# A change to a kernel

A Trainium2 kernel in raw Bass. Each change is traced through the code before it is run; then its result is given, and at the end why.

## The inputs

From the reference program:

~~~python
D_MODEL = 1024
BATCH = 1
SEQ = 512
DEPTH = 2
CHUNK = 64
RMS_EPS = 1e-6
S5_WIDTH = 512
S5_GROUP_CH = 16
S5_GROUPS = S5_WIDTH // S5_GROUP_CH
S5_STATE = 64
ML_HEADS = 4
ML_HEAD_DIM = 128
ML_WIDTH = ML_HEADS * ML_HEAD_DIM
ML_CONV = 4
AB_IN = S5_WIDTH + 3 * ML_WIDTH
AB_OUT = S5_WIDTH + ML_WIDTH
SWA_Q_HEADS = 16
SWA_KV_HEADS = 2
SWA_GROUP = SWA_Q_HEADS // SWA_KV_HEADS
SWA_HEAD_DIM = 64
SWA_WINDOW = 128
SWA_WIN_CHUNKS = SWA_WINDOW // CHUNK
SWA_QKV = (SWA_Q_HEADS + 2 * SWA_KV_HEADS) * SWA_HEAD_DIM
N_REL_BUCKETS = 32
REL_MAX_DIST = 128
D_FF = 2816
FFN_CONV = 3
N_EVEN = (DEPTH + 1) // 2
N_ODD = DEPTH // 2
kernel_name = 'hybrid_s5_mlstm_swa_convffn'
~~~

The reference program's inputs, by name, type and shape:

~~~text
x: float32 [1, 512, 1024]
rel_bias: float32 [32, 16]
norm_mix_g: float32 [2, 1024]
norm_ffn_g: float32 [2, 1024]
norm_final_g: float32 [1024]
ffn_w_up: float32 [2, 1024, 5632]
ffn_conv_w: float32 [2, 3, 2816]
ffn_conv_b: float32 [2, 2816]
ffn_w_down: float32 [2, 2816, 1024]
ab_w_in: float32 [1, 1024, 2048]
s5_log_dt: float32 [1, 32]
s5_a_re: float32 [1, 32, 64]
s5_a_im: float32 [1, 32, 64]
s5_b_re: float32 [1, 32, 64, 16]
s5_b_im: float32 [1, 32, 64, 16]
s5_c_re: float32 [1, 32, 16, 64]
s5_c_im: float32 [1, 32, 16, 64]
s5_d: float32 [1, 512]
s5_w_glu: float32 [1, 512, 512]
ml_conv_w: float32 [1, 4, 512]
ml_conv_b: float32 [1, 512]
ml_w_q: float32 [1, 4, 128, 128]
ml_w_k: float32 [1, 4, 128, 128]
ml_w_gates: float32 [1, 1536, 8]
ml_b_gates: float32 [1, 8]
ml_norm_g: float32 [1, 512]
ab_w_out: float32 [1, 1024, 1024]
swa_w_qkv: float32 [1, 1024, 1280]
swa_b_qkv: float32 [1, 1280]
swa_sinks: float32 [1, 16]
swa_w_o: float32 [1, 1024, 1024]
~~~

## The kernel

This version passes the check below. Parts that the changes do not touch are left out, as marked.

~~~python
from contextlib import ExitStack
import numpy as np
import concourse.bass as bass
from concourse import mybir
P = 128
SEQ = 512
DM = 1024
KB = DM // P
D_FF = 2816
FJ = D_FF // P
HEADS = 4
SB = SEQ // P
GROUPS, GCH, STATE = 32, 16, 64
PAIRS = GROUPS // 2
CH = P // GCH
NCH = SEQ // CH
SUP = 8
HALF_CH = NCH // 2
# ... lines 19 to 44 left out
RAWS, RING = 2, 4
# ... lines 46 to 69 left out
class Steps:
    def __init__(self, sem):
        self.sem, self.n, self.i, self.per = sem, 0, None, 0
    def up(self, ins):
        ins.then_inc(self.sem, 1)
        self.n += 1
# ... lines 76 to 82 left out
def build(nc, wstream, xT, params, bc, consts, band, outT, u_scratch):
# ... lines 84 to 86 left out
    def sem(name):
        return ctx.enter_context(nc.semaphore(name))
    top = [nc.sbuf_base + (-nc.sbuf_base) % 64]
    def at(name, shape, offset, dt=f32):
        return nc.alloc_sbuf_tensor_at(name, shape, dt, offset=offset)
# ... lines 92 to 97 left out
    raw = sb("raw", [P, RAWS, 8 * P])
    whi = sb("whi", [P, RING, 8 * P], f32r)
# ... lines 100 to 104 left out
    ident, later = con[:, 0, :], con[:, 1, :]
# ... lines 106 to 111 left out
    sum_hi, sum_lo = (at(n, [P, SEQ], sq_at + k, f32r) for n, k in (("sum_hi", 0), ("sum_lo", 2048)))
    ssum_at = top[0]
# ... lines 114 to 119 left out
    def cols(name, parts=P):
        o, n = COLS[name]
        return prm[0:parts, o:o + n]
    base = top[0]
    end = nc.sbuf_usable_end
    def plan(*items, start=base):
        o, out = start, []
        for name, shape, dt in items:
            out.append(at(name, shape, o, dt))
            o += size(shape)
        assert o <= end, (items[0][0], o - end)
        return out
    h_at = end - size([P, KB, SEQ]) - (end - size([P, KB, SEQ])) % 64
    h = at("h", [P, KB, SEQ], h_at)
    ahi, alo, gpad, cbuf, sbuf, vbuf, abuf = plan(
# ... lines 135 to 137 left out
    F2 = [P, PAIRS, P]
    F4 = [P, 2, PAIRS, P]
    (ff, gg, qT, kT, uc, uperm, xchi, xclo, sigo, xs, ksb) = plan(
# ... lines 141 to 143 left out
        ("xs", [P, 2, PAIRS, NCH], f32), ("ksb", [P, GROUPS, GCH], f32))
# ... lines 145 to 149 left out
    toep = at("toep", [P, CH, GROUPS, GCH], gg_at)
    gtmp = at("gtmp", [P, 2, PAIRS, GCH], base)
    gsig = at("gsig", [P, 4, SEQ], base)
    xin = at("xin", [P, KB, SEQ], m1_at)
    m1re = at("m1re", F2, xc_at)
    m1im = at("m1im", F2, xc_at + 8192)
    ga = at("ga", [P, 4, SEQ], m1_at)
    ysb = at("ysb", [P, 2, CH, 8, GCH], m1_at + 8192)
    vT = at("vT", [P, HEADS, SEQ], v_at)
    hb = at("hb", [P, 2, SEQ], v_at)
    otok = at("otok", [P, 2, SB, P], v_at + 4096)
    vtok = at("vtok", [P, HEADS, SB, P + 1], xc_at)
    past_v = xc_at + size([P, HEADS, SB, P + 1])
    yaf = at("yaf", [P, 4, SEQ], xc_at)
    lfs = at("lf", [32 + HEADS, SEQ], past_v)
    f_rows = slice(32, 32 + HEADS)
    lf = lfs[f_rows, :]
    arow = at("arow", [HEADS, SEQ], xc_at + 8192 + 4096)
# ... lines 168 to 181 stand in the diff
    uprod = at("uprod", [P, 2, PAIRS, HALF_CH], gg_at + 4096)
    xr = at("xr", [P, 2, 2, PAIRS, HALF_CH], gg_at + 8192)
    kt = at("kt", [P, SEQ], tail + 4096)
    dmask = at("dmask", [P, SEQ], pt_at)
    skipb = at("skipb", [GCH, SEQ], ssum_at - 2048)
    rtmp = at("rtmp", [P, 2, 2, PAIRS, GCH], tail + 4096 + 2112)
    fre, fim = ff[:, 0, :, :], ff[:, 1, :, :]
    gre, gim = gg[:, 0, :, :], gg[:, 1, :, :]
    (aq, akd, avT, vwin, bandsb, sbuf2, pbuf, ptb, ohi, olo, st) = plan(
        ("aq", [P, 8, SEQ], f32), ("akd", [P, 2, WIN + SEQ], f32), ("avT", [P, WIN + SEQ], f32),
        ("vwin", [P, NC, P], f32), ("bandsb", [P, QH, P], f32), ("sbuf2", [P, 2, 4, KW], f32),
        ("pbuf", [P, 4, 4, KW], f32), ("ptb", [P, 2, SEQ], f32), ("ohi", [P, 8, SEQ], f32r),
        ("olo", [P, 8, SEQ], f32r), ("st", [P, 4, 3, 4], f32))
    assert base + 5 * 16384 + 4096 <= h_at
    outb = at("outb", [P, KB, SEQ], xn_at)
# ... lines 197 to 203 stand in the diff
    params_in, con_in, bc_in, band_in = sem("params_in"), sem("con_in"), sem("bc_in"), sem("band_in")
    x_in = [sem(f"x_in{k}") for k in range(KB)]
    consts_set = sem("consts_set")
    pads_set = sem("pads_set")
    sq_done, acc_done = sem("sq_done"), sem("acc_done")
# ... lines 209 to 226 left out
    absf_done, expf_done, lnf_done, rows_done, sum_rows, floor_cols = (sem(n) for n in (
        "absf_done", "expf_done", "lnf_done", "rows_done", "sum_rows", "floor_cols"))
# ... lines 229 to 239 left out
    g0_done, g_mid, q_done, q_evac, k_evac, f_done = (sem(n) for n in (
        "g0_done", "g_mid", "q_done", "q_evac", "k_evac", "f_done"))
    kt_copied, kt_ready = sem("kt_copied"), sem("kt_ready")
    c_negated, f_last = sem("c_negated"), sem("f_last")
# ... lines 244 to 250 stand in the diff
    kdup_in = sem("kdup_in")
    qkv_done, vwin_ready, vwin_copied = sem("qkv_done"), sem("vwin_ready"), sem("vwin_copied")
    asc_ready, asc_read, asc_done, aexp_done, anorm_done, apt_ready, apt_copied, ao_ready = (sem(n) for n in (
        "asc_ready", "asc_read", "asc_done", "aexp_done", "anorm_done", "apt_ready", "apt_copied", "ao_ready"))
# ... lines 255 to 274 left out
    def _(sp):
        pairs_of = wstream[0:T_END - 1].rearrange("(r s) p f -> r s p f", s=RAWS)
        sp.dma_start(prm[:, 0:NFIRST], params[:, 0:NFIRST]).then_inc(gain_in, 16)
        for k in range(KB):
            sp.dma_start(xin[:, k, :], xT[:, k, :]).then_inc(x_in[k], 16)
            if k < 4:
                part = slice(512 * (k % 2), 512 * (k % 2) + 512)
                sp.dma_start(raw[:, k // 2, part], wstream[k // 2][:, part]).then_inc(
                    raw_in[k // 2] if k % 2 else half_in[k // 2], 16)
            if k == 4:
                sp.dma_start(prm[:, NFIRST:NCOL], params[:, NFIRST:NCOL]).then_inc(params_in, 16)
        for t in (2, 3):
            for k in range(2):
                part = slice(512 * k, 512 * k + 512)
                if k:
                    sp.wait_ge(lo_done, t - 1)
                else:
                    sp.wait_ge(half_lo, t - 1)
                sp.dma_start(raw[:, t % RAWS, part], wstream[t][:, part]).then_inc(
                    raw_in[t % RAWS] if k else half_in[t], 16)
        sp.dma_start(con[:, :, :], consts).then_inc(con_in, 16)
        def load(t, s, need):
            sp.wait_ge(lo_done, need)
            sp.dma_start(raw[:, s, :], wstream[t]).then_inc(raw_in[s], 16)
        def loads(t0, t1):
            with sp.Fori(t0 // 2, t1 // 2) as r:
                need0, need1 = sp.snap(r * 2 - 1), sp.snap(r * 2)
                sp.wait_ge(lo_done, need0)
                sp.dma_start(raw[:, 0, :], pairs_of[r, 0]).then_inc(raw_in[0], 16)
                sp.wait_ge(lo_done, need1)
                sp.dma_start(raw[:, 1, :], pairs_of[r, 1]).then_inc(raw_in[1], 16)
        sp.dma_start(bcp[:, :, :], bc).then_inc(bc_in, 16)
        for t in range(4, 9):
            load(t, t % RAWS, t - 1)
# ... lines 309 to 351 left out
    def _(pool):
        steps = Steps(pool_step)
        G = nc.gpsimd
        def do(ins):
            steps.up(ins)
        def settle():
            pool.wait_ge(pool_step, steps.value())
        G.memset(ones[:, :], 1.0)
        G.memset(prm[:, NCOL:NCOL + 1], EPS)
        G.memset(mean_w, 1.0 / DM).then_inc(consts_set, 1)
        G.memset(xpad[:, 0:3], 0.0)
        G.memset(cdiag[:, :, :, :, :], 0.0)
        G.memset(xs[:, :, :, 0:1], 0.0).then_inc(pads_set, 1)
# ... lines 365 to 367 left out
        def add_square(n, m):
            pool.wait_ge(sq_done, n + 1)
            if m == 0:
                pool.wait_ge(mean_done, n // KB)
                G.tensor_copy(ssum[:, :], sq[:, m % 2, :]).then_inc(acc_done, 1)
            else:
                pool.wait_ge(acc_done, n)
                G.tensor_tensor(ssum[:, :], ssum[:, :], sq[:, m % 2, :], ALU.add).then_inc(acc_done, 1)
        pool.wait_ge(gain_in, 16)
# ... lines 377 to 400 left out
        G.tensor_tensor(den, Tt[:, 0, pole], Tt[:, 1, pole], ALU.add).then_inc(lam_sq, 1)
# ... lines 402 to 443 left out
        def wide(ap):
            return ap.unsqueeze(1).unsqueeze(3).to_broadcast([P, 2, PAIRS, GCH])
        def g_step(s, src, br, bi, last=None):
# ... lines 447 to 449 left out
            tt(gg[:, 0, :, s * GCH:(s + 1) * GCH], T5[:, 0], U5[:, 1], ALU.subtract)
            ins = G.tensor_tensor(gg[:, 1, :, s * GCH:(s + 1) * GCH], T5[:, 1], U5[:, 0], ALU.add)
            steps.up(ins) if last is None else ins.then_inc(last, 1)
# ... lines 453 to 456 left out
        Tq, Uq = (ptmp[:, k:k + 2, 0:8 * PAIRS].rearrange("p r (a b) -> p r a b", b=2 * PAIRS) for k in (0, 2))
        pool.wait_ge(g0_done, 1)
        settle()
        for n in (1, 2, 4):
            q_re, q_im = (qq[:, r, n - 1, :].unsqueeze(1).unsqueeze(1).to_broadcast([P, 2, n, 2 * PAIRS])
                          for r in range(2))
            tt(Tq[:, :, 0:n, :], qq[:, :, 0:n, :], q_re, ALU.mult)
            tt(Uq[:, :, 0:n, :], qq[:, :, 0:n, :], q_im, ALU.mult)
            settle()
            tt(qq[:, 0, n:2 * n, :], Tq[:, 0, 0:n, :], Uq[:, 1, 0:n, :], ALU.subtract)
            ins = G.tensor_tensor(qq[:, 1, n:2 * n, :], Tq[:, 1, 0:n, :], Uq[:, 0, 0:n, :], ALU.add)
            ins.then_inc(q_done, 1) if n == 4 else steps.up(ins)
# ... lines 469 to 472 left out
        for s in range(5, CH):
            g_step(s, gg[:, :, :, 0:GCH], qq[:, 0, s - 1, pole], qq[:, 1, s - 1, pole], g_built)
            pool.wait_ge(g_built, s - 4)
            settle()
        Z, Tz, Uz, radii = qq[:, :, CH - 1, turning], Tt[:, :, turning], Uu[:, :, turning], C[:, 0, turning]
# ... lines 478 to 483 left out
        tt(turn[:, :, :, 0], Z, both(Uz[:, 0, :]), ALU.mult)
        settle()
        tt(Tz, turn[:, :, :, 0], qq[:, :, CH - 1, pole], ALU.mult)
        settle()
        G.tensor_tensor(radii, Tz[:, 0, :], Tz[:, 1, :], ALU.add).then_inc(radius_done, 1)
        n = 1
        while n < HALF_CH:
            Tn, Un = (ptmp[:, k:k + 2, 0:n * PAIRS].rearrange("p r (a b) -> p r a b", b=n) for k in (0, 2))
            t_re, t_im = (turn[:, r:r + 1, :, n - 1:n].to_broadcast([P, 2, PAIRS, n]) for r in range(2))
            tt(Tn, turn[:, :, :, 0:n], t_re, ALU.mult)
            tt(Un, turn[:, :, :, 0:n], t_im, ALU.mult)
            settle()
            tt(turn[:, 0, :, n:2 * n], Tn[:, 0], Un[:, 1], ALU.subtract)
            tt(turn[:, 1, :, n:2 * n], Tn[:, 1], Un[:, 0], ALU.add)
# ... lines 498 to 501 left out
        tt(jump, turn[:, :, :, HALF_CH - 1], both(radii), ALU.mult)
        CC = bcp[:, 2:4, :].rearrange("p r (a b) -> p r a b", b=GCH)
# ... lines 504 to 506 left out
        for s in range(5, CH):
            tt(T5, CC, wide(qq[:, 0, s, pole]), ALU.mult)
            tt(U5, CC, wide(qq[:, 1, s, pole]), ALU.mult)
            settle()
            slot = slice(s * GCH, (s + 1) * GCH)
            tt(ff[:, 0, :, slot], T5[:, 0], U5[:, 1], ALU.add)
# ... lines 513 to 519 stand in the diff
                        cols("ddiag", GCH).unsqueeze(2).to_broadcast([GCH, GROUPS, GCH]),
                        ALU.mult).then_inc(skip_set, 1)
        def turned_by(dst, src, back, after_sum=0):
            tt(tprod[:, :, :, :], src, turn[:, 0:1, :, :].to_broadcast([P, 2, PAIRS, HALF_CH]), ALU.mult)
            if after_sum:
                pool.wait_ge(hms_added, after_sum)
            tt(uprod[:, :, :, :], src, turn[:, 1:2, :, :].to_broadcast([P, 2, PAIRS, HALF_CH]), ALU.mult)
            settle()
            tt(dst[:, 0], tprod[:, 0], uprod[:, 1], ALU.add if back else ALU.subtract)
            return G.tensor_tensor(dst[:, 1], tprod[:, 1], uprod[:, 0], ALU.subtract if back else ALU.add)
        part = [xs[:, :, :, HALF_CH * b:HALF_CH * (b + 1)] for b in range(2)]
# ... lines 531 to 533 left out
        for b in range(2):
            turned_by(xr[:, b], part[b], True).then_inc(turned, 1)
            pool.wait_ge(turned, b + 1)
            settle()
        end, head = xr[:, 0, :, :, HALF_CH - 1], xr[:, 1, :, :, 0]
        pool.wait_ge(turned_scan, 2)
        product(end, jump[:, 0, :], jump[:, 1, :], Tz, Uz)
        tt(Tz[:, 0, :], Tz[:, 0, :], Uz[:, 1, :], ALU.subtract)
        tt(Tz[:, 1, :], Tz[:, 1, :], Uz[:, 0, :], ALU.add)
        settle()
        G.tensor_tensor(head, head, Tz, ALU.add).then_inc(carry_done, 1)
        for b in range(2):
# ... lines 546 to 548 left out
            turned_by(part[b], xr[:, b], False, after_sum=b).then_inc(scan_done, 1)
            pool.wait_ge(scan_done, b + 1)
            settle()
        G.memset(toep[:, 6:8, :, :], 0.0).then_inc(toep_clear, 1)
        G.memset(toep[:, 0:4, :, :], 0.0).then_inc(toep_clear, 1)
        for hd in range(HEADS - 1):
            pool.wait_ge(ybhi_done, hd + 1)
            G.tensor_tensor(xlo[:, 4 + hd, :], hb[:, hd % 2, :], xhi[:, 4 + hd, :].bitcast(f32),
                            ALU.subtract).then_inc(yb_done, 1)
        sum_squares(1)
        sum_squares(2)
        for w in range(2 * NC):
            p4 = pbuf[:, w % 4, :, 0:KW - 1]
            pool.wait_ge(asum_inv, w + 1)
            G.tensor_tensor(p4, p4, st[:, w % 4, 2, :].unsqueeze(2).to_broadcast([P, 4, P]),
# ... lines 564 to 568 left out
    def _(act):
        steps = Steps(act_step)
        A = nc.scalar.activation
        def split_hi(t, i=0, per=0):
            act.wait_ge(raw_in[t % RAWS], i * (8 * per) + 16 * (t // RAWS + 1))
            if t >= RING:
                wait_tile_used(act, (t - RING, i, per) if per else t - RING)
            A(whi[:, t % RING, :], raw[:, t % RAWS, :], ACT.Copy).then_inc(hi_done, 1)
# ... lines 577 to 593 left out
        def row_sum_hi(n):
            act.wait_ge(acc_done, KB * (n + 1))
            A(sum_hi[:, :], ssum[:, :], ACT.Copy).then_inc(sum_high, 1)
# ... lines 597 to 607 left out
        act.preload_act_table_set("natural_log_exp_and_others")
        act.wait_ge(gain_in, 16)
        A(sm[:, 39, :], cols("ldt"), ACT.Exp).then_inc(dt_done, 1)
        for k in range(KB):
            act.wait_ge(x_in[k], 16)
# ... lines 613 to 619 stand in the diff
        split_hi(RING)
        row_factor(0)
        act.wait_ge(bc_in, 16)
        A(bcp[:, 3, :], bcp[:, 3, :], ACT.Copy, scale=-1.0).then_inc(c_negated, 1)
        for t in range(1, 10):
            split_hi(t + RING)
            if 5 <= t < 9:
# ... lines 627 to 630 left out
                A(xcf[:, :], bank[7][:, :], ACT.Silu).then_inc(xcf_done, 1)
                act.wait_ge(xcf_done, m + 1)
                A(xchi[:, m, :], xcf[:, :], ACT.Copy).then_inc(xchi_done, 1)
        act.wait_ge(c_negated, 1)
        act.wait_ge(pads_set, 1)
        for f in range(2):
            r = slice(STATE * f, STATE * f + STATE)
            A(cdiag[r, :, :, f, :], bcp[r, 2:4, :].rearrange("p r (j i) -> p r j i", i=GCH),
              ACT.Copy).then_inc(cdiag_set, 1)
        split_hi(T_QK + 2)
        for hd in range(HEADS):
            act.wait_ge(qk_ready, hd + 1)
            A(qT[:, hd, :], bank[QK_BANK[hd]][:, :], ACT.Copy).then_inc(q_evac, 1)
        split_hi(T_QK + 3)
        for hd in range(HEADS):
            act.wait_ge(qk_ready, HEADS + hd + 1)
            A(kT[:, hd, :], bank[QK_BANK[hd]][:, :], ACT.Copy).then_inc(k_evac, 1)
        split_hi(T_QK + RING)
        for b in range(8):
            act.wait_ge(m1_ready, b + 1)
            dst = (m1re if b < 4 else m1im)[:, 4 * (b % 4):4 * (b % 4) + 4, :]
            A(dst, bank[4 + b % 4][:, :].rearrange("p (j q) -> p j q", q=P), ACT.Copy).then_inc(m1_copied, 1)
        act.wait_ge(k_ready, 1)
        A(kt[:, :], bank[3][:, :], ACT.Copy).then_inc(kt_copied, 1)
        for r in range(2):
            act.wait_ge(s5in_ready, r + 1)
            for k in range(2):
                ins = A(xs[:, r, 8 * k:8 * k + 8, 1:NCH],
                        bank[4 + 2 * r + k][:, :].rearrange("p (j c) -> p j c", c=NCH)[:, :, 0:NCH - 1], ACT.Copy)
            ins.then_inc(s5in_copied, 1)
        for hd in range(HEADS):
            act.wait_ge(vtok_ready, hd + 1)
            if hd == HEADS - 1:
                A(vtok[:, :, :, P:P + 1], ones[:, 0:HEADS * SB].rearrange("p (h s o) -> p h s o", s=SB, o=1), ACT.Copy)
            A(vtok[:, hd, :, 0:P], bank[4 + hd][:, :].rearrange("p (s v) -> p s v", v=P),
              ACT.Copy).then_inc(vtok_copied, 1)
# ... lines 667 to 673 stand in the diff
        A(lf, lf, ACT.Ln, bias=1.0).then_inc(lnf_done, 1)
        act.wait_ge(min_done, 1)
        act.wait_ge(radius_done, 1)
        radius = bank[1][:, :].rearrange("p (j c) -> p j c", c=HALF_CH)
        A(radius[:, :, 0:1], ones[:, 0:1].unsqueeze(2).to_broadcast([P, PAIRS, 1]), ACT.Copy, scale=0.0)
        A(radius[:, :, 1:], sm[:, 23, :].unsqueeze(2).to_broadcast([P, PAIRS, HALF_CH - 1]),
          ACT.Copy).then_inc(radius_set, 1)
        split_hi(T_O + RING)
        split_hi(T_O + 1 + RING)
        def decay(hd, s):
            act.wait_ge(nmb_ready, hd + 1)
            act.wait_ge(masked, hd + 1)
            if hd:
                act.wait_ge(w_done, SB * (hd - 1) + s + 1)
            ins = A(ebuf[:, E_AT[s]:E_AT[s] + P], dmask[:, P * s:P * s + P], ACT.Exp, bias=acol[:, s, hd:hd + 1])
            if s < SB - 1:
                ins = A(ebuf[:, E_AT[s] + P:E_AT[s] + E_WIDTH[s]], bank[2][:, P * (s + 1):], ACT.Exp,
                        bias=acol[:, s, hd:hd + 1])
            ins.then_inc(e_done, 1)
        def head_squares(hd):
            act.wait_ge(w_used, SB * (hd + 1))
            for k in range(2):
                ins = A(hsm[:, hd % 2, 0, 2 * k:2 * k + 2], tokens(hd, k)[:, :, P], ACT.Square, scale=EPS ** 0.5)
# ... lines 697 to 699 left out
            for t in range(SB):
                ins = A(otok[:, hd % 2, t, :], tokens(hd, t // 2)[:, t % 2, 0:P], ACT.Square, scale=float(P) ** -0.5,
                        accum_out=hsm[:, hd % 2, 1, t:t + 1])
            ins.then_inc(hsq_done, 1)
        def head_factor(hd):
            act.wait_ge(hms_added, hd + 1)
            steps.up(A(hsm[:, hd % 2, 2, :], hsm[:, hd % 2, 2, :], ACT.Ln))
            act.wait_ge(act_step, steps.value())
            A(hsm[:, hd % 2, 2, :], hsm[:, hd % 2, 2, :], ACT.Exp, scale=-0.5).then_inc(hfac_done, 1)
        def head_hi(hd):
            act.wait_ge(head_gated, hd + 1)
            A(xhi[:, 4 + hd, :], hb[:, hd % 2, :], ACT.Copy).then_inc(ybhi_done, 1)
        def s5_output(q):
            act.wait_ge(y_ready, q + 1)
            for f in range(2):
                first = 4 * (q % 2) + 2 * f
                A(ysb[:, q // 2, :, first:first + 2, :].rearrange("p t j i -> p j t i"),
                  bank[Y_BANK[q % 2] + f][:, 0:2 * P].rearrange("p (j t i) -> p j t i", t=CH, i=GCH),
                  ACT.Copy).then_inc(y_copied, 1)
        def s5_gelu(half):
# ... lines 720 to 725 left out
            for m in (2 * half, 2 * half + 1):
                A(xhi[:, m, :], ga[:, m, :], ACT.Copy).then_inc(gahi_done, 1)
        act.wait_ge(acol_copied, 1)
        for s in range(SB):
# ... lines 730 to 735 left out
        A(floor[:, :, :], bank[3][:, 0:SB * HEADS].rearrange("p (s h) -> p s h", h=HEADS), ACT.Exp,
          scale=-2.0).then_inc(floor_set, 1)
        for hd in range(HEADS):
# ... lines 739 to 767 left out
        def gated_hi(m):
            act.wait_ge(out_freed, O_GLU + m + 1)
            A(xhi[:, m, :], yaf[:, m, :], ACT.Copy).then_inc(yahi_done, 1)
# ... lines 771 to 779 left out
        def fresh_hi(g, m):
            A(xhi[:, m, :], h[:, m, :], ACT.Copy, scale=col(g, m)).then_inc(xhi_done, 1)
# ... lines 782 to 804 left out
        def mlp(l):
            t0, d0 = T_UP[l], T_DN[l]
            with act.Fori(0, FJ // 2) as i:
                for jj in range(2):
# ... lines 809 to 814 left out
                    A(ahi[:, i * 2 + jj, :], abuf[:, :], ACT.Copy).then_inc(ahi_done, 1)
            n = 1 + 2 * l + 1
            def down(i, last):
                for s in range(12):
# ... lines 819 to 822 left out
                    if ends:
                        act.wait_ge(out_freed, i * 4 + (O_DN[l] + m + 1))
                        square(h[:, i * 4 + m, :], KB * n + m, m % 2, i, 4)
                        if l == 0:
                            o = COLS["g_mix1"][0] + m
                            A(xhi[:, i * 4 + m, :], h[:, i * 4 + m, :], ACT.Copy,
# ... lines 829 to 849 left out
        def item_probs(v):
# ... lines 851 to 853 left out
            A(ptb[:, v % 2, :], bank[6][:, :], ACT.Copy).then_inc(apt_copied, 1)
        def item_hi(v):
            act.wait_ge(ao_ready, v + 1)
            A(ohi[:, v // 2, 256 * (v % 2):256 * (v % 2) + 256], bank[7][:, 0:256], ACT.Copy).then_inc(ohi_done, 1)
        for m in range(3):
            split_hi(T_QKV + m + RING)
            if m == 1:
                for b in range(2):
                    act.wait_ge(vwin_ready, b + 1)
                    A(vwin[:, 4 * b:4 * b + 4, :], bank[4 + b][:, :].rearrange("p (c v) -> p c v", v=P),
                      ACT.Copy).then_inc(vwin_copied, 1)
# ... lines 865 to 878 left out
    def _(dve):
        steps = Steps(dve_step)
        V = nc.vector
        def settle():
            dve.wait_ge(dve_step, steps.value())
        def split_lo(t, i=0, per=0):
            dve.wait_ge(hi_done, i * per + (t + 1))
            V.tensor_tensor(wlo[:, t % RING, :], raw[:, t % RAWS, :], whi[:, t % RING, :].bitcast(f32),
                            ALU.subtract).then_inc(lo_done, 1)
        def operand_lo(src, g, k, m):
            dve.wait_ge(xhi_done, KB * k + m + 1)
            V.scalar_tensor_tensor(out=xlo[:, m, :], in0=src[:, m, :], scalar=col(g, m),
                                   in1=xhi[:, m, :].bitcast(f32), op0=ALU.mult,
                                   op1=ALU.subtract).then_inc(xlo_done, 1)
# ... lines 893 to 898 stand in the diff
            dve.wait_ge(xhi_done, k + 1)
            V.scalar_tensor_tensor(out=xlo[:, k, :], in0=xin[:, k, :], scalar=col("g_mix0", k),
# ... lines 901 to 907 stand in the diff
        for m in range(KB):
            dve.wait_ge(sq_done, m + 1)
            if m:
                dve.wait_ge(acc_done, m)
                V.tensor_tensor(ssum[:, :], ssum[:, :], sq[:, m % 2, :], ALU.add).then_inc(acc_done, 1)
# ... lines 913 to 918 left out
        V.reciprocal(sm[:, 26, :], sm[:, 26, :]).then_inc(s5_recip, 1)
# ... lines 920 to 922 left out
        def wide(ap):
            return ap.unsqueeze(1).unsqueeze(3).to_broadcast([P, 2, PAIRS, GCH])
        t5, u5 = gtmp, bank[5][:, :].rearrange("p (r j i) -> p r j i", r=2, i=GCH)
        qp = bank[4][:, 0:2 * SUP * PAIRS].rearrange("p (r k j) -> p r k j", r=2, j=PAIRS)
        def g_step(s):
            steps.up(V.tensor_tensor(t5[:, :, :, :], gg[:, :, :, 0:GCH], wide(qp[:, 0, s - 1, :]), ALU.mult))
            steps.up(V.tensor_tensor(u5, gg[:, :, :, 0:GCH], wide(qp[:, 1, s - 1, :]), ALU.mult))
            settle()
            part = slice(s * GCH, (s + 1) * GCH)
            steps.up(V.tensor_tensor(gg[:, 0, :, part], t5[:, 0], u5[:, 1], ALU.subtract))
            V.tensor_tensor(gg[:, 1, :, part], t5[:, 1], u5[:, 0], ALU.add).then_inc(g_mid, 1)
            settle()
            dve.wait_ge(g_mid, s)
        c2 = bcp[:, 2:4, :].rearrange("p r (j i) -> p r j i", i=GCH)
# ... lines 937 to 944 left out
        qr = bank[2][:, 0:2 * SUP * PAIRS].rearrange("p (r k j) -> p r k j", r=2, j=PAIRS)
        ur = bank[1][:, :].rearrange("p (r j i) -> p r j i", r=2, i=GCH)
        def read_out(s):
            steps.up(V.tensor_tensor(rtmp[:, 0], c2, wide(qr[:, 0, s, :]), ALU.mult))
            steps.up(V.tensor_tensor(ur, c2, wide(qr[:, 1, s, :]), ALU.mult))
            settle()
            part = slice(s * GCH, (s + 1) * GCH)
            steps.up(V.tensor_tensor(ff[:, 0, :, part], rtmp[:, 0, 0], ur[:, 1], ALU.add))
            V.tensor_tensor(ff[:, 1, :, part], rtmp[:, 0, 1], ur[:, 0], ALU.subtract).then_inc(f_done, 1)
# ... lines 954 to 958 left out
        def conv_lo(m):
            dve.wait_ge(xchi_done, m + 1)
            V.tensor_tensor(xclo[:, m, :], xcf[:, :], xchi[:, m, :].bitcast(f32),
                            ALU.subtract).then_inc(xclo_done, 1)
        for t in range(12):
# ... lines 964 to 973 left out
            elif t < 8:
                if m:
                    dve.wait_ge(mconv_done, m)
                V.tensor_tensor(xpad[:, 3:], src[:, :], rstd[:, :], ALU.mult).then_inc(out_freed, 1)
# ... lines 978 to 984 left out
                steps.up(V.tensor_scalar(acc, xpad[:, 3:], col("mlw", 4 * m + 3), col("mlb", m), ALU.mult, ALU.add))
                for w in (2, 1, 0):
                    settle()
                    ins = V.scalar_tensor_tensor(out=acc, in0=xpad[:, w:w + SEQ], scalar=col("mlw", 4 * m + w),
                                                 in1=acc, op0=ALU.mult, op1=ALU.add)
                    if w:
                        steps.up(ins)
# ... lines 992 to 1006 left out
        steps.up(V.tensor_copy(qp, qq[:, :, :, 0:PAIRS]))
# ... lines 1008 to 1014 left out
        steps.up(V.tensor_copy(qr, qq[:, :, :, 0:PAIRS]))
# ... lines 1016 to 1023 left out
        split_lo(T_QK + RING)
        dve.wait_ge(kt_ready, 1)
        k_rows = bank[6][:, :].rearrange("p (g i) -> p g i", i=GCH)
        V.tensor_copy(ksb[:, :, :], k_rows).then_inc(k_copied, 1)
        dve.wait_ge(k_copied, 1)
# ... lines 1029 to 1035 stand in the diff
        V.scalar_tensor_tensor(out=lf_p, in0=bank[0][f_rows, :], scalar=0.0, in1=lf,
                               op0=ALU.min, op1=ALU.subtract).then_inc(min_done, 1)
        dve.wait_ge(min_done, 1)
        steps.up(V.tensor_tensor_scan(fcum[:, :], ones[f_rows, 0:1].to_broadcast([HEADS, SEQ]), lf_p, 0.0,
                                      ALU.mult, ALU.add))
        out_gate(1)
        settle()
        dve.wait_ge(fsel_ready, 1)
        steps.up(V.tensor_tensor(a_p, bank[0][0:HEADS, :], fcum[:, :], ALU.subtract))
        settle()
        V.tensor_copy(arow[:, :], a_p).then_inc(arow_done, 1)
# ... lines 1047 to 1056 stand in the diff
        dve.wait_ge(acol_ready, 1)
        V.tensor_copy(acol[:, :, :], bank[5][:, 0:SB * HEADS].rearrange("p (s h) -> p s h", h=HEADS)
                      ).then_inc(acol_copied, 1)
        def weights(k):
            hd, s = k // SB, k % SB
# ... lines 1062 to 1068 left out
        def mask_decay(hd):
            dve.wait_ge(nmb_ready, hd + 1)
            V.tensor_tensor(dmask[:, :].rearrange("p (s k) -> p s k", k=P),
                            bank[2][:, :].rearrange("p (s k) -> p s k", k=P),
                            later.unsqueeze(1).to_broadcast([P, SB, P]), ALU.add).then_inc(masked, 1)
        def head_floor(hd):
            dve.wait_ge(floor_set, 1)
            dve.wait_ge(dsq_done, hd + 1)
            V.scalar_tensor_tensor(out=hsm[:, hd % 2, 0, :], in0=floor[:, :, hd], scalar=EPS, in1=hsm[:, hd % 2, 0, :],
                                   op0=ALU.mult, op1=ALU.max).then_inc(floored, 1)
        def head_sum(hd):
            dve.wait_ge(floored, hd + 1)
            dve.wait_ge(hsq_done, hd + 1)
            V.tensor_tensor(hsm[:, hd % 2, 2, :], hsm[:, hd % 2, 0, :], hsm[:, hd % 2, 1, :],
                            ALU.add).then_inc(hms_added, 1)
        def head_scale(hd):
            dve.wait_ge(hfac_done, hd + 1)
            for k in range(2):
                ins = V.tensor_tensor(otok[:, hd % 2, 2 * k:2 * k + 2, :], tokens(hd, k)[:, :, 0:P],
                                      hsm[:, hd % 2, 2, 2 * k:2 * k + 2].unsqueeze(2).to_broadcast([P, 2, P]), ALU.mult)
# ... lines 1089 to 1096 left out
        def head_lo(hd):
            dve.wait_ge(ybhi_done, hd + 1)
            V.tensor_tensor(xlo[:, 4 + hd, :], hb[:, hd % 2, :], xhi[:, 4 + hd, :].bitcast(f32),
                            ALU.subtract).then_inc(yb_done, 1)
# ... lines 1101 to 1112 left out
        weights(SB)
        for hd in range(1, HEADS):
            weights(SB * hd + 1)
            head_floor(hd - 1)
            head_sum(hd - 1)
            weights(SB * hd + 2)
# ... lines 1119 to 1121 left out
            weights(SB * hd + 3)
            if hd + 1 < HEADS:
                weights(SB * (hd + 1))
# ... lines 1125 to 1135 left out
        for m in range(4):
            dve.wait_ge(gahi_done, m + 1)
            V.tensor_tensor(xlo[:, m, :], ga[:, m, :], xhi[:, m, :].bitcast(f32),
                            ALU.subtract).then_inc(galo_done, 1)
        def gated_lo(m):
            dve.wait_ge(yahi_done, m + 1)
            V.tensor_tensor(xlo[:, m, :], yaf[:, m, :], xhi[:, m, :].bitcast(f32),
                            ALU.subtract).then_inc(ya_done, 1)
# ... lines 1144 to 1186 left out
        def mlp(l):
            t0, d0, fw = T_UP[l], T_DN[l], "fw%d" % l
            V.memset(gpad[:, 0:2], 0.0)
            with dve.Fori(0, FJ // 2) as i:
                steps.enter(i, 4)
                for jj in range(2):
# ... lines 1193 to 1218 left out
                    V.tensor_tensor(alo[:, i * 2 + jj, :], abuf[:, :], ahi[:, i * 2 + jj, :].bitcast(f32),
                                    ALU.subtract).then_inc(alo_done, 1)
# ... lines 1221 to 1224 left out
            def down(i, last):
                for s in range(8 if last else 12):
                    wait_tile_used(dve, (d0 + s, i, 12))
                    if s % 3 == 2 and not (last and s == 11):
# ... lines 1229 to 1233 left out
                        if l == 0:
# ... lines 1235 to 1237 left out
                            V.scalar_tensor_tensor(
                                out=xlo[:, i * 4 + m, :], in0=h[:, i * 4 + m, :],
                                scalar=prm[:, bass.ds(i * 4 + o, 1)], in1=xhi[:, i * 4 + m, :].bitcast(f32),
                                op0=ALU.mult, op1=ALU.subtract).then_inc(xlo_done, 1)
# ... lines 1242 to 1282 left out
        def scores(w):
            pair, part = w // 2, w % 2
# ... lines 1285 to 1310 left out
        def item_lo(v):
            part = slice(256 * (v % 2), 256 * (v % 2) + 256)
            dve.wait_ge(ohi_done, v + 1)
            V.tensor_tensor(olo[:, v // 2, part], bank[7][:, 0:256], ohi[:, v // 2, part].bitcast(f32),
                            ALU.subtract).then_inc(olo_done, 1)
# ... lines 1316 to 1338 left out
        def scale_half(hf, m0, m1):
            out = outb[:, m0:m1, HALF[hf]]
            V.tensor_tensor(out, out, rstd[:, HALF[hf]].unsqueeze(1).to_broadcast([P, m1 - m0, SEQ // 2]),
# ... lines 1342 to 1359 left out
    def _(pe):
        MM = nc.tensor.matmul
        def block3(dst, slot, b, rhi, rlo, start, stop):
            wh, wl = whi[:, slot, b * P:(b + 1) * P], wlo[:, slot, b * P:(b + 1) * P]
            MM(dst, wh, rhi, start=start, stop=False)
            MM(dst, wh, rlo, start=False, stop=False)
            return MM(dst, wl, rhi, start=False, stop=stop)
# ... lines 1367 to 1377 left out
        def mean(n):
            pe.wait_ge(sum_split, n + 1)
            MM(bank[7][:, :], mean_r[:, :], sum_hi[:, :], start=True, stop=False)
            MM(bank[7][:, :], mean_r[:, :], sum_lo[:, :], start=False, stop=True).then_inc(mean_done, 1)
        def transpose(dst, src, k):
            return nc.tensor.transpose(dst, src, ident[0:k, 0:k])
        pe.wait_ge(consts_set, 1)
        for _ in range(10):
            MM(bank[6][:, 0:P], ones[:, :], ones[:, :], start=True, stop=True)
        for t in range(RING):
            for b in (2 * t, 2 * t + 1):
# ... lines 1389 to 1395 stand in the diff
                for m in range(4):
                    MM(bank[m][:, :], column(whi, m), xlo[:, b, :], start=False, stop=False)
                pe.wait_ge(lo_done if b % 2 else half_lo, t + 1)
                for m in range(4):
                    ins = MM(bank[m][:, :], column(wlo, m), xhi[:, b, :], start=False, stop=b == KB - 1)
# ... lines 1401 to 1439 left out
        for k in range(12):
            q = k % 4
            ins = MM(bank[0][32 * q:32 * q + 8, :], cols("wg")[:, 8 * k:8 * k + 8],
# ... lines 1443 to 1447 left out
        for jb in range(4):
            for r, g in enumerate((gre, gim)):
                for q in range(4):
                    j = 4 * jb + q
                    ins = MM(bank[3][32 * q:32 * q + 32, jb * P:(jb + 1) * P],
# ... lines 1453 to 1457 left out
        for r, m1 in enumerate((m1re, m1im)):
            for g in range(GROUPS):
                p0, j = STATE * (g % 2), g // 2
                ins = MM(bank[4 + 2 * r + j // 8][p0:p0 + STATE, (j % 8) * NCH:(j % 8 + 1) * NCH],
                         m1[:, j, p0:p0 + STATE], uc[:, g, :], start=True, stop=True)
            ins.then_inc(s5in_ready, 1)
        for hd in range(HEADS):
            pe.wait_ge(s5in_copied, 1 + hd // 2)
            for s in range(SB):
# ... lines 1467 to 1471 left out
        MM(bank[0][0:32 + HEADS, :], cols("selg", 104), g8[:, :], start=True, stop=True).then_inc(fsel_ready, 1)
# ... lines 1473 to 1479 left out
        pe.wait_ge(arow_done, 1)
        for s in range(SB):
            ins = transpose(bank[5][:, s * HEADS:(s + 1) * HEADS], arow[:, s * P:(s + 1) * P], HEADS)
        ins.then_inc(acol_ready, 1)
# ... lines 1484 to 1492 stand in the diff
            if k >= 2:
                pe.wait_ge(w_done, k - 1)
            MM(bank[4 + k % 2][:, 0:SEQ - P * s], kT[:, hd, s * P:(s + 1) * P], qT[:, hd, s * P:],
               start=True, stop=True).then_inc(sc_ready, 1)
        def turn_output(hd):
# ... lines 1498 to 1500 left out
            for t in range(SB):
                ins = transpose(bank[3][:, P * t:P * t + P], otok[:, hd % 2, t, :], P)
            ins.then_inc(o_turned, 1)
        def s5_output(q):
# ... lines 1505 to 1508 left out
            for jj in range(2):
                for f in range(2):
                    for cg in range(2):
                        g = 2 * (4 * q + 2 * jj + cg) + f
                        MM(y(f, cg, jj), uc[:, g, :], toep[:, :, g, :], start=jj == 0, stop=False)
            for jj in range(2):
                for r in range(2):
                    for f in range(2):
                        for cg in range(2):
                            j, k = 4 * q + 2 * jj + cg, slice(STATE * f, STATE * f + STATE)
                            ins = MM(y(f, cg, jj), xs[k, r, j, 0:NCH], ff[k, r, j, :], start=False,
# ... lines 1520 to 1531 left out
        pe.wait_ge(rows_done, 1)
# ... lines 1533 to 1540 left out
        for s in range(SB):
            ins = transpose(bank[3][:, s * HEADS:(s + 1) * HEADS], fcum[:, s * P:(s + 1) * P], HEADS)
        ins.then_inc(floor_cols, 1)
        for hd in range(HEADS):
            for s in range(SB):
                k = SB * hd + s
# ... lines 1547 to 1551 left out
                for t in range(s, SB):
                    ins = MM(tokens(hd, t // 2)[:, t % 2, :], wbuf[:, k % 2, P * (t - s):P * (t - s) + P],
                             vtok[:, hd, s, :], start=s == 0 and t % 2 == 0, stop=s == t and t % 2 == 1)
                ins.then_inc(w_used, 1)
                if k + 2 < SB * HEADS:
# ... lines 1557 to 1682 left out
        def item_scores(w):
            pair, part = w // 2, w % 2
# ... lines 1685 to 1705 left out
        def item_out(v):
            pair, part = v // 2, v % 2
# ... lines 1708 to 1770 left out
def kernel(**inputs):
# ... lines 1772 to 1788 left out
    def mlp(l):
        up = _tiles(a["ffn_w_up"][l])
# ... lines 1791 to 1793 left out
        for w in _tiles(a["ffn_w_down"][l]):
            for k0, k1 in ((0, 8), (8, 15), (15, FJ)):
                part = w[:, k0 * P:k1 * P]
# ... lines 1797 to 1831 left out
    selg = np.zeros((P, 32 + HEADS), f32)
# ... lines 1833 to 1857 left out
~~~

## The check

Each version is built for the chip and then run in the instruction-level simulator with its race detector on. The run must end, and the outputs must be finite and agree with the reference within bounds. A version can fail by a data race, a semaphore race, a deadlock, NaN or inf, wrong values, a read of memory that it has not written, or a refusal by the build. The simulator fills memory that was never written with NaN and refuses most reads of bytes that still belong to an earlier tile.

## Change 1, to the kernel above

~~~diff
--- before.py
+++ after.py
@@ -168,14 +168,14 @@
     fcum = at("fcum", [HEADS, SEQ], xc_at + 8192 + 6144)
     wbuf = at("wbuf", [P, 2, SEQ], past_v)
     cdiag = at("cdiag", [P, 2, PAIRS, 2, GCH], sigo_at + 4096)
-    nm = at("nm", [32 + HEADS, SEQ], ssum_at - 4096, f32r)
+    nmrow = at("nmrow", [HEADS, SEQ], ssum_at - 4096)
     g8 = at("g8", [104, SEQ], ssum_at)
     tail = sigo_at + 8192 + size([P, 2, PAIRS, NCH]) + 2048
-    bcp, xpad, cacc, xcf, ptmp, sm, qq, acol, turn, floor, hsm, selr = plan(
+    bcp, xpad, cacc, xcf, ptmp, sm, qq, acol, turn, floor, hsm = plan(
         ("bcp", [P, 4, PAIRS * GCH], f32), ("xpad", [P, 3 + SEQ], f32), ("cacc", [P, SEQ], f32),
         ("xcf", [P, SEQ], f32), ("ptmp", [P, 4, 256], f32), ("sm", [P, 40, PAIRS], f32),
         ("qq", [P, 2, SUP, 2 * PAIRS], f32), ("acol", [P, SB, HEADS], f32),
-        ("turn", [P, 2, PAIRS, HALF_CH], f32), ("floor", [P, SB, HEADS], f32), ("hsm", [P, 2, 3, SB], f32), ("selr", [P, HEADS], f32r), start=tail)
+        ("turn", [P, 2, PAIRS, HALF_CH], f32), ("floor", [P, SB, HEADS], f32), ("hsm", [P, 2, 3, SB], f32), start=tail)
     pt_at = tail + 4096 + 2112 + 2 * 2048
     ebuf = at("ebuf", [P, sum(E_WIDTH)], tail + 4096)
     tprod = at("tprod", [P, 2, PAIRS, HALF_CH], gg_at)
@@ -197,7 +197,7 @@
     bank = [ctx.enter_context(nc.psum_tensor(f"bank{b}", [P, SEQ], f32)) for b in range(8)]
     raw_in = [sem(f"raw_in{s}") for s in range(RAWS)]
     half_in = [sem(f"half_in{t}") for t in range(RING)]
-    gain_in, half_hi, half_lo = sem("gain_in"), sem("half_hi"), sem("half_lo")
+    gain_in, first_hi, half_hi, half_lo = sem("gain_in"), sem("first_hi"), sem("half_hi"), sem("half_lo")
     hi_done, lo_done = sem("hi_done"), sem("lo_done")
     tile_used = sem("tile_used")
     out_freed = sem("out_freed")
@@ -244,7 +244,6 @@
     sum_high, sum_split = sem("sum_high"), sem("sum_split")
     masked = sem("masked")
     radius_done, radius_set, min_done = sem("radius_done"), sem("radius_set"), sem("min_done")
-    nm_clear, sel_set = sem("nm_clear"), sem("sel_set")
     arow_done, toep_mid = sem("arow_done"), sem("toep_mid")
     turned, turned_scan, carry_done, skip_set = (sem(n) for n in (
         "turned", "turned_scan", "carry_done", "skip_set"))
@@ -513,7 +512,6 @@
             G.tensor_tensor(ff[:, 1, :, slot], T5[:, 1], U5[:, 0], ALU.subtract).then_inc(f_last, 1)
             pool.wait_ge(f_last, s - 4)
             settle()
-        G.memset(nm[:, :].bitcast(f32), 0.0).then_inc(nm_clear, 1)
         pool.wait_ge(params_in, 16)
         G.tensor_tensor(skipb[:, :].rearrange("p (g i) -> p g i", i=GCH),
                         ident[0:GCH, 0:GCH].unsqueeze(1).to_broadcast([GCH, GROUPS, GCH]),
@@ -613,7 +611,8 @@
             A(xhi[:, k, :], xin[:, k, :], ACT.Copy, scale=col("g_mix0", k)).then_inc(xhi_done, 1)
             t, part = k // 2, slice(512 * (k % 2), 512 * (k % 2) + 512)
             act.wait_ge(raw_in[t % RAWS] if k % 2 else half_in[t], 16 * (t // RAWS + 1) if k % 2 else 16)
-            A(whi[:, t, part], raw[:, t % RAWS, part], ACT.Copy).then_inc(hi_done if k % 2 else half_hi, 1)
+            if k:
+                A(whi[:, t, part], raw[:, t % RAWS, part], ACT.Copy).then_inc(hi_done if k % 2 else half_hi, 1)
         for m in range(KB):
             square(xin[:, m, :], m, m % 2)
         row_sum_hi(0)
@@ -667,7 +666,6 @@
         act.preload_act_table_set("natural_log_exp_and_others")
         act.wait_ge(fsel_ready, 1)
         A(lf, bank[0][f_rows, :], ACT.Abs).then_inc(absf_done, 1)
-        A(selr[0:32 + HEADS, :], cols("selg", 32 + HEADS)[:, 0:HEADS], ACT.Copy).then_inc(sel_set, 1)
         act.wait_ge(absf_done, 1)
         A(lf, lf, ACT.Exp, scale=-1.0).then_inc(expf_done, 1)
         act.wait_ge(expf_done, 1)
@@ -893,6 +891,8 @@
         def row_sum_lo(n):
             dve.wait_ge(sum_high, n + 1)
             V.tensor_tensor(sum_lo[:, :], ssum[:, :], sum_hi[:, :].bitcast(f32), ALU.subtract).then_inc(sum_split, 1)
+        dve.wait_ge(half_in[0], 16)
+        V.tensor_copy(whi[:, 0, 0:512], raw[:, 0, 0:512]).then_inc(first_hi, 1)
         dve.wait_ge(gain_in, 16)
         for k in range(KB):
             dve.wait_ge(x_in[k], 16)
@@ -901,7 +901,7 @@
                                    in1=xhi[:, k, :].bitcast(f32), op0=ALU.mult,
                                    op1=ALU.subtract).then_inc(xlo_done, 1)
             t, part = k // 2, slice(512 * (k % 2), 512 * (k % 2) + 512)
-            dve.wait_ge(hi_done if k % 2 else half_hi, t + 1)
+            dve.wait_ge(*((hi_done, t + 1) if k % 2 else (half_hi, t) if k else (first_hi, 1)))
             V.tensor_tensor(wlo[:, t, part], raw[:, t % RAWS, part], whi[:, t, part].bitcast(f32),
                             ALU.subtract).then_inc(lo_done if k % 2 else half_lo, 1)
         dve.wait_ge(params_in, 16)
@@ -1029,7 +1029,6 @@
         dve.wait_ge(skip_set, 1)
         V.tensor_tensor(ksb[0:GCH, :, :], k_rows[0:GCH], skipb[:, :].rearrange("p (g i) -> p g i", i=GCH),
                         ALU.add).then_inc(k_final, 1)
-        dve.wait_ge(nm_clear, 1)
         dve.wait_ge(lnf_done, 1)
         dve.wait_ge(vtok_copied, HEADS)
         lf_p, a_p, peak = bank[7][f_rows, :], bank[7][0:HEADS, :], bank[6][0:HEADS, :]
@@ -1047,10 +1046,7 @@
         dve.wait_ge(arow_done, 1)
         steps.up(V.tensor_tensor_scan(peak, arow[:, :], a_p, 0.0, ALU.max, ALU.max))
         settle()
-        steps.up(V.tensor_scalar(nm[0:HEADS, :], peak, -1.0, None, ALU.mult))
-        settle()
-        V.scalar_tensor_tensor(out=nm[f_rows, :], in0=peak, scalar=-1.0, in1=nm[0:HEADS, :].bitcast(f32),
-                               op0=ALU.mult, op1=ALU.subtract).then_inc(rows_done, 1)
+        V.tensor_scalar(nmrow[:, :], peak, -1.0, None, ALU.mult).then_inc(rows_done, 1)
         V.tensor_tensor(fcum[:, :], peak, fcum[:, :], ALU.add).then_inc(sum_rows, 1)
         turned_half(0)
         turned_half(1)
@@ -1389,7 +1385,7 @@
                 def column(w, m):
                     return w[:, t, (4 * (b % 2) + m) * P:(4 * (b % 2) + m + 1) * P]
                 pe.wait_ge(xhi_done, b + 1)
-                pe.wait_ge(hi_done if b % 2 else half_hi, t + 1)
+                pe.wait_ge(*((hi_done, t + 1) if b % 2 else (half_hi, t) if b else (first_hi, 1)))
                 for m in range(4):
                     MM(bank[m][:, :], column(whi, m), xhi[:, b, :], start=b == 0, stop=False)
                 pe.wait_ge(xlo_done, b + 1)
@@ -1484,9 +1480,7 @@
         def broadcast_max(hd):
             if hd:
                 pe.wait_ge(e_done, SB * hd)
-            else:
-                pe.wait_ge(sel_set, 1)
-            MM(bank[2][:, :], selr[0:32 + HEADS, hd:hd + 1].to_broadcast([32 + HEADS, P]), nm[:, :],
+            MM(bank[2][:, :], ident[0:HEADS, hd:hd + 1].to_broadcast([HEADS, P]), nmrow[:, :],
                start=True, stop=True).then_inc(nmb_ready, 1)
         def head_scores(k):
             hd, s = k // SB, k % SB
~~~

### Trace

1. Hunks in order.
 - Layout: `nm` [36, 512] f32r becomes `nmrow` [4, 512] f32 at the same offset `ssum_at - 4096`; `selr`, last in its plan, goes.
 - Semaphores: `first_hi` is added; `nm_clear` and `sel_set` go.
 - Pool loses the memset of `nm`.
 - ACT skips the `whi` copy for k = 0 and loses the `selr` copy.
 - DVE gains a `tensor_copy` into `whi[:, 0, 0:512]`, changes its `half_hi` wait, loses the `nm_clear` wait, and writes `nmrow` in one instruction.
 - PE changes its `half_hi` wait, and `broadcast_max` uses `ident` and `nmrow` with no `sel_set` wait.

2. Layout. `selr` stood after `hsm`, so no earlier item of the plan moves. `nmrow` takes 2048 bytes per partition at `ssum_at - 4096`, exactly where `nm` began. `skipb` at `ssum_at - 2048` starts where it ends. No space grows.

3. First weight half, the data source. SP for k = 0 issues `raw[:, 0, 0:512]` with `half_in[0]` += 16, after the gain and x loads and with no wait before it. DVE now begins with `dve.wait_ge(half_in[0], 16)`. One DMA feeds that semaphore (t = 0, k = 0), so 16 means all data landed. SP does not wait on DVE before this, so no cycle forms.

4. First weight half, the consumers. Does every wait still have a reachable count? ACT increments for even k: k = 0 none, k = 2 makes `half_hi` 1, k = 4 makes 2, k = 6 makes 3. DVE waits: k = 0 `first_hi` 1; k = 2 (t = 1) `half_hi` 1; k = 4 `half_hi` 2; k = 6 `half_hi` 3. PE waits the same for b = 0, 2, 4, 6. Odd k are unchanged: `hi_done` 1, 2, 3, 4. The counts agree, and each value still identifies one copy.

5. Same-engine hazard on DVE. The copy writes `whi[:, 0, 0:512]` and the subtract reads it. The Trainium skill's VectorE page says a same-engine read after write needs a semaphore. The subtract at k = 0 waits `first_hi` 1, which the copy raises on completion. Closed by `(half_hi, t) if k else (first_hi, 1)`.

6. Reuse of the buffers. SP refills `raw[:, 0, 0:512]` for t = 2 after `half_lo` >= 1. That increment comes from the k = 0 subtract, which started after `first_hi`, hence after the copy had finished reading. The next writer of `whi[:, 0, 0:512]` is `split_hi(RING)`, gated by `wait_tile_used` of tile 0; PE issued tile 0 after waiting `first_hi` and `half_lo`, so both DVE accesses are ordered before it. ACT still waits on `half_in[0]` at k = 0 with no `whi` copy for k = 0 behind it, which is harmless.

7. Is the DVE copy a valid producer of f32r? The output tile is f32r and the input f32, as with DVE's own f32r outputs such as `xlo`. The low half is computed as `raw - whi`, so whichever rounding the copy applies, the residual restores it. The sum of high and low stays accurate.

8. `nmrow` writer. `steps.up(V.tensor_tensor_scan(peak, ...))`, then `settle()`, then `V.tensor_scalar(nmrow[:, :], peak, -1.0, None, ALU.mult)` raising `rows_done`. `peak` is `bank[6][0:HEADS, :]`, four PSUM partitions and a single PSUM input; the output is four SBUF partitions from 0. All 4 x 512 elements are written, so no zero fill is needed. The old rows 4 to 31 needed the memset because K was 36; K is now 4.

9. What went with `nm_clear`? It ordered Pool's memset before DVE's `nm` writes. The memset is gone, and DVE still waits `skip_set`, a later Pool increment. Does the region's older occupant, apparently `sum_hi` (at `sq_at`), still have readers? PE reads it in `mean(0)`. DVE waits `fsel_ready` before this point, raised by a PE matmul that follows the mean whose result normalises the activations feeding the gates; the Trainium skill's TensorE page states that matmuls complete in program order. DVE's own read of `sum_hi` feeds `sum_split`, which PE awaited before that mean. ACT's write came earlier still. Closed.

10. `broadcast_max` operands. `ident[0:HEADS, hd:hd+1].to_broadcast([HEADS, P])` is f32 [4, 128]; `nmrow` is f32 [4, 512]; both start at partition 0 and have matching dtypes. Column `hd` of the identity is one at row `hd`, so every output row is 1.0 times `-peak[hd]`: hd = 0 picks row 0, hd = 3 picks row 3. The old form added a high row and a low row of the same value, so the result agrees. The output is 512 fp32 columns, one bank.

11. What went with `sel_set`? It ordered ACT's `selr` copy, and ACT's earlier `Abs` read of bank 0, before PE. DVE waits `lnf_done`, a later increment on that ACT chain, before producing `rows_done`, and PE waits `rows_done` before the head section. The call of `broadcast_max(0)` itself is in a left-out line; the printed `pe.wait_ge(rows_done, 1)` stands directly before that gap. For hd = 1 to 3, `e_done` at 4, 8, 12 still protects bank 2 from ACT's readers, and `decay` waits `masked`, so DVE's bank 2 read is covered too.

12. Who has written `ident`? It is `con[:, 0, :]`, filled by a DMA on `con_in`. PE has already used it to transpose `arow` into bank 5 after `arow_done`, ahead of these matmuls on the same queue. DVE reached `arow_done` after `skip_set`, and Pool's `skipb` product itself reads `ident`. The operand is written and ordered before this use.

13. Late reuse of `nmrow`'s bytes. The next squares go to `sq` after the block's output exists, which depends on all four heads and hence on the last `broadcast_max`. That dependency chain is unchanged by the smaller tile.

14. Weighing. No count is left unreachable, no unordered pair appears, and the arithmetic matches. The riskiest new access is DVE's copy into `whi[:, 0, 0:512]`, read by DVE and PE; the two waits on `first_hi` close it. The remaining doubt is the left-out lines around the calls. The version is expected to pass.

Verdict before the run: it passes the check (chance of passing: 88 in 100).

### Result

The version passed the check. It also gave the right result on a Trainium2 chip.

## Why change 1 passed

A near version failed with a semaphore race:

~~~text
SemaphoreRace: Activation (I-769) increments semaphore 107:half_hi from 1 to 2 and is not ordered after DVE (I-1897)'s wait for it >= 1, which can be met by DVE (I-1891) (incremented it to 1) and also by this update: on hardware the wait may pass after either.
~~~

From that version to this one:

~~~diff
--- before.py
+++ after.py
@@ -198,5 +198,5 @@
     raw_in = [sem(f"raw_in{s}") for s in range(RAWS)]
     half_in = [sem(f"half_in{t}") for t in range(RING)]
-    gain_in, half_hi, half_lo = sem("gain_in"), sem("half_hi"), sem("half_lo")
+    gain_in, first_hi, half_hi, half_lo = sem("gain_in"), sem("first_hi"), sem("half_hi"), sem("half_lo")
     hi_done, lo_done = sem("hi_done"), sem("lo_done")
     tile_used = sem("tile_used")
@@ -893,5 +893,5 @@
             V.tensor_tensor(sum_lo[:, :], ssum[:, :], sum_hi[:, :].bitcast(f32), ALU.subtract).then_inc(sum_split, 1)
         dve.wait_ge(half_in[0], 16)
-        V.tensor_copy(whi[:, 0, 0:512], raw[:, 0, 0:512]).then_inc(half_hi, 1)
+        V.tensor_copy(whi[:, 0, 0:512], raw[:, 0, 0:512]).then_inc(first_hi, 1)
         dve.wait_ge(gain_in, 16)
         for k in range(KB):
@@ -902,5 +902,5 @@
                                    op1=ALU.subtract).then_inc(xlo_done, 1)
             t, part = k // 2, slice(512 * (k % 2), 512 * (k % 2) + 512)
-            dve.wait_ge(hi_done if k % 2 else half_hi, t + 1)
+            dve.wait_ge(*((hi_done, t + 1) if k % 2 else (half_hi, t) if k else (first_hi, 1)))
             V.tensor_tensor(wlo[:, t, part], raw[:, t % RAWS, part], whi[:, t, part].bitcast(f32),
                             ALU.subtract).then_inc(lo_done if k % 2 else half_lo, 1)
@@ -1386,5 +1386,5 @@
                     return w[:, t, (4 * (b % 2) + m) * P:(4 * (b % 2) + m + 1) * P]
                 pe.wait_ge(xhi_done, b + 1)
-                pe.wait_ge(hi_done if b % 2 else half_hi, t + 1)
+                pe.wait_ge(*((hi_done, t + 1) if b % 2 else (half_hi, t) if b else (first_hi, 1)))
                 for m in range(4):
                     MM(bank[m][:, :], column(whi, m), xhi[:, b, :], start=b == 0, stop=False)
~~~

The riskiest move is the first half-tile copy, which goes from ACT to DVE: `V.tensor_copy(whi[:, 0, 0:512], raw[:, 0, 0:512]).then_inc(first_hi, 1)`. Data order is kept by DVE's own wait on `half_in[0]` before it and by the waits on `first_hi` at k = 0 (DVE) and b = 0 (PE).

The choice of semaphore decides the case. In the near version the same copy raised `half_hi`, which ACT also raises for k = 2, 4, 6, and DVE waited `half_hi` >= 1 at k = 0. Nothing in the printed lines makes ACT's k = 2 copy wait for DVE's copy or for that wait. The message states the rule: DVE (I-1891) took the count to 1, Activation (I-769) took it from 1 to 2 ordered after neither DVE's wait (I-1897) nor, by the printed lines, DVE's increment, so either update could meet that wait. I-1891 is likely the copy and I-769 likely ACT's k = 2 copy. On hardware the wait could then pass on ACT's update alone.

Here `first_hi` has one increment, and `half_hi` has ACT as its only incrementer, 1, 2, 3, matching `(half_hi, t)` for t = 1, 2, 3. ACT executes its copies in order, so value t implies the copy for tile t.

The row-maximum change holds too: `nmrow` is fully written before `rows_done`, and K falls to 4.

The trace in hindsight. The forecast was right. Steps 3 to 5 decided it: the recount of `half_hi` (1, 2, 3 against waits 1, 2, 3) and the single increment of `first_hi` are correct, though step 4 did not say that two engines sharing one semaphore is the danger the new name avoids. Step 9 guesses where it says "apparently `sum_hi` (at `sq_at`)" is the older occupant: `sq_at` is not printed in relation to `ssum_at - 4096`, so the printed lines neither confirm nor refute it. Steps 6, 9, 11 and 13 rest partly on left-out lines (`wait_tile_used`, the call of `broadcast_max`, the later squares). The result settles the open doubts for the simulator, and the chip run gave the right result.

To carry over. When one of several copies counted on a semaphore moves to another engine, check that each wait value can be met only by the increment it names; where an unordered second incrementer can also meet a wait, order it or give it its own semaphore.
